# A change to a kernel

A Trainium2 kernel in Tile. Each change is traced through the code before it is run; then its result is given, and at the end why.

## The inputs

From the reference program:

~~~python
D_MODEL = 1024
BATCH = 1
SEQ = 256
DEPTH = 2
GRID_W = 64
CTX_LEN = 256
N_MIXERS = 4
EPS = 1e-6
ROPE_THETA = 10000.0
Q_BLOCK = 128
FNET_GROUPS = 8
FNET_GROUP_DIM = D_MODEL // FNET_GROUPS
DIFF_HEAD_DIM = 64
DIFF_HEADS = D_MODEL // (2 * DIFF_HEAD_DIM)
HGRN_EXPAND = 128
HGRN_HEADS = D_MODEL // HGRN_EXPAND
HGRN_HEAD_V = D_MODEL // HGRN_HEADS
HGRN_FORGET_DIM = HGRN_HEADS * HGRN_EXPAND
HGRN_CHUNK = 64
GQA_HEAD_DIM = 128
GQA_Q_HEADS = D_MODEL // GQA_HEAD_DIM
GQA_KV_HEADS = 2
GQA_GROUP = GQA_Q_HEADS // GQA_KV_HEADS
D_FF = -(-8 * D_MODEL // (3 * 256)) * 256
N_FNET_LAYERS = len(range(0, DEPTH, N_MIXERS))
N_DIFF_LAYERS = len(range(1, DEPTH, N_MIXERS))
N_HGRN_LAYERS = len(range(2, DEPTH, N_MIXERS))
N_GQA_LAYERS = len(range(3, DEPTH, N_MIXERS))
DEPTH_2 = 1
N_META = 16
MLA_HEADS = 8
MLA_NOPE = 128
MLA_ROPE = 64
MLA_V = 128
MLA_Q_RANK = 256
MLA_KV_RANK = 256
MLA_WIDTH = MLA_HEADS * MLA_V
ROPE_BASE = 10000.0
NA_HEADS = 16
NA_HEAD_DIM = 64
def setup_inputs(seed=0):
    out = dict(first_inputs(seed))
    for name, value in second_inputs(seed + 1).items():
        if name != "x":
            out[name + "_2"] = value
    return out
def setup_inputs(seed=0):
    import zlib
    import numpy as np
    out = dict(_drawn_inputs(seed))
    spreads = {}
    factors = {'fnet_b_out': 7.473,
     'diff_q_gain': 8.0,
     'diff_k_gain': 8.0,
     'diff_lambda': 2.975,
     'diff_subln_gain': 5.308,
     'norm_w_2': 5.962,
     'q_lat_norm_w_2': 8.0,
     'kv_lat_norm_w_2': 8.0,
     'mla_qn_w_2': 8.0,
     'mla_qpe_w_2': 8.0,
     'mla_kn_w_2': 8.0,
     'mla_kpe_w_2': 8.0,
     'na_q_norm_w_2': 8.0,
     'na_k_norm_w_2': 8.0,
     'na_meta_bias_2': 3.872}
    for name, (base, spread) in spreads.items():
        noise = np.random.default_rng([zlib.crc32(name.encode()), seed]).standard_normal(out[name].shape)
        drawn = base * np.exp(spread * noise) if base else spread * noise
        out[name] = jnp.asarray(drawn.astype(out[name].dtype))
    for name, factor in factors.items():
        out[name] = (out[name] * factor).astype(out[name].dtype)
    return out
~~~

## The kernel

This version passes the check below. Parts that the changes do not touch are left out, as marked.

~~~python
import math
from contextlib import ExitStack
import numpy as np
import concourse.bass as bass
import concourse.tile as tile
from concourse import mybir
F32 = mybir.dt.float32
F32R = mybir.dt.float32r
I32 = mybir.dt.int32
AF = mybir.ActivationFunctionType
ALU = mybir.AluOpType
AX = mybir.AxisListType
# ... lines 13 to 16 left out
T = 256
NM = 16
# ... lines 19 to 30 left out
BANKS = {"mm": 3, "aux": 2, "att": 3}
LAM_INIT = 0.8 - 0.6 * math.exp(-0.3 * 1)
MASKED = -1e30
ADA_PE = ((0, 1), (0, 0), (0, 2), (0, 4), (0, 5))
ADA_DVE = ((0, 3), (1, 0), (1, 1), (1, 2), (1, 3), (1, 4), (1, 5))
_t = np.arange(T)
PERM = (_t % 4) * GRID_W + _t // 4
def _fnet_tables():
    n = PERM[:, None].astype(np.float64)
    l = np.arange(129)[None, :].astype(np.float64)
# ... lines 41 to 45 left out
    d = np.arange(128, dtype=np.float64)
# ... lines 47 to 49 left out
    return (cs.reshape(2, 128, 260).transpose(1, 0, 2).astype(np.float32),
            dd.astype(np.float32))
def _rope_tables():
    f32 = np.float32
    inv = f32(10000.0) ** (-np.arange(16, dtype=f32) / f32(16))
# ... lines 55 to 58 left out
    inv = f32(10000.0) ** (-(np.arange(0, 64, 2, dtype=f32) / f32(64)))
    pos = np.concatenate([np.arange(NM), NM + PERM]).astype(f32)
    return diff, _rope_pair(pos[:, None] * inv[None, :])
def _rope_pair(ang):
    c, s = np.cos(ang).T, np.sin(ang).T
    return np.stack([np.concatenate([c, c, c, c]), np.concatenate([-s, s, -s, s])], axis=1).astype(np.float32)
def _selectors():
    p = np.arange(128)
    sel2 = np.zeros((128, 4, 32), np.float32)
    sel1 = np.zeros((128, 4, 32), np.float32)
    for i in range(4):
        sel2[p, i, 2 * i + p // 64] = 1.0 / 64
        sel1[:, i, i] = 1.0 / 128
# ... lines 72 to 90 stand in the diff
    def add(self, name, a):
        a = np.asarray(a, np.float32).reshape(128, -1)
        self.at[name] = (self.n, a.shape[1])
        self.parts.append(a)
        self.n += a.shape[1]
    def array(self):
        return np.ascontiguousarray(np.concatenate(self.parts, axis=1))
def _cols(v):
    return np.asarray(v).reshape(-1, 128).T
def _wt(w, f=128):
    k, n = w.shape
    return np.ascontiguousarray(w.reshape(k // 128, 128, n // f, f).transpose(2, 1, 0, 3))
def _halves(w):
    return np.ascontiguousarray(_wt(w).reshape(4, 2, 128, 2, 4, 128).transpose(3, 0, 2, 1, 4, 5).reshape(2, 4, 128, KT, 128))
def prepare(i):
# ... lines 106 to 109 left out
    a["xtok"] = np.ascontiguousarray(tok.reshape(4, 128, D).transpose(1, 0, 2))
    a["xT"] = np.ascontiguousarray(tok.T.reshape(KT, 128, 2 * T).transpose(1, 0, 2))
    a["metaT"] = np.ascontiguousarray(i["meta_tokens_2"].T.reshape(KT, 128, NM).transpose(1, 0, 2))
# ... lines 113 to 117 left out
    sw = np.concatenate([np.arange(32, 64), np.arange(32)])
    sw = np.concatenate([sw, 64 + sw])
    for n in ("q", "k"):
        g = i[f"diff_{n}_gain"][0].reshape(128)
# ... lines 122 to 135 left out
    v.add("lam", np.broadcast_to(i["diff_lambda"][0].reshape(1, 256), (128, 256)))
# ... lines 137 to 141 left out
    c.add("ident", np.eye(128))
# ... lines 143 to 146 left out
    a["back"] = np.concatenate([back2.reshape(128, -1), back1.reshape(128, -1)], axis=1)
    a["rope_d"], a["rope_m"] = rd, rm
    a["dft"] = np.concatenate([cs.reshape(128, -1), dd.reshape(128, -1)], axis=1)
    w = i["w_ada"].reshape(2, KT, 128, 6, D).transpose(0, 3, 1, 2, 4)
    a["ada_k"] = np.stack([w[l, ch] for l, ch in ADA_PE])
    w = np.concatenate([i["w_ada"][l][:, D * ch: D * ch + D] for l, ch in ADA_DVE], axis=1)
    a["ada_f"] = np.ascontiguousarray(w.T).reshape(len(ADA_DVE), KT, 128, D)
    a["cond_row"] = np.stack([i["c"][0], i["c_ctx"]]).reshape(1, 2, D)
# ... lines 155 to 166 left out
    w = i["w_uq_2"][0].reshape(256, 8, 192)
    a["uqn"], a["uqp"] = _wt(w[:, :, :128].reshape(256, D), 512), _wt(w[:, :, 128:].reshape(256, 512), 256)
    w = i["w_ukv_2"][0].reshape(256, 8, 256)
    a["ukn"], a["uv"] = _wt(w[:, :, :128].reshape(256, D), 512), _wt(w[:, :, 128:].reshape(256, D), 512)
# ... lines 171 to 179 left out
def both(*gens):
    gens = list(gens)
    while gens:
        for g in list(gens):
            if next(g, gens) is gens:
                gens.remove(g)
class Fill:
# ... lines 187 to 201 left out
    def rest(self):
        while self.step():
            pass
        assert self.wait is None
# ... lines 206 to 216 left out
class Weights:
# ... lines 218 to 225 left out
    def pump(self):
        nc = self.net.nc
        moved = True
        while moved:
            moved = False
            if self.n_split < self.n_dma and self.n_split <= self.cur + self.ahead:
                n = self.n_split
                key, ap = self.entries[n]
                if self.hl_used < self.hl_bufs:
                    shape = list(ap.shape)
                    cols = int(np.prod(shape[1:]))
# ... lines 237 to 254 left out
            if self.n_dma < len(self.entries) and self.raw_used < self.raw_bufs:
                n = self.n_dma
                key, ap = self.entries[n]
                cols = int(np.prod(ap.shape[1:]))
# ... lines 259 to 274 left out
class Net:
# ... lines 276 to 283 left out
        self.ps = pool("ps", space=PSUM)
# ... lines 285 to 333 left out
    def psum(self, shape, tag="mm"):
        t = self.ps.tile([128, 512], F32, tag=tag, name=tag, bufs=BANKS[tag])
        return t[: shape[0], : shape[1]]
    def mm3(self, out, a, b, first, last):
        mm = self.nc.tensor.matmul
        mm(out, a[0], b[0], start=first, stop=False)
        mm(out, a[0], b[1], start=False, stop=False)
        return mm(out, a[1], b[0], start=False, stop=last)
# ... lines 342 to 345 left out
    def put(self, dst, src):
        if len(dst) == 2:
            return self.split(dst[0], dst[1], src)
        return self.nc.scalar.copy(dst[0], src)
# ... lines 350 to 357 left out
    def cst(self, name):
        o, n = self.cat[name]
        return self.consts[:, o: o + n]
    def setup(self):
# ... lines 362 to 367 left out
        self.ones = keep.tile([128, 128], F32, name="ones")
# ... lines 369 to 393 left out
    def ada_pe(self, l, ch, tiles=(None,) * 8, tag="aux"):
        nc = self.nc
        ps = self.psum([128, 256], tag)
# ... lines 397 to 405 left out
        pt = self.psum([128, 256], tag)
        for q in range(2):
            nc.tensor.transpose(pt[:, 128 * q: 128 * q + 128], sb[:, 128 * q: 128 * q + 128], self.cst("ident"))
        bias = self.vec("b_ada").rearrange("p (l c k) -> p l c k", l=2, c=6)[:, l, ch]
# ... lines 410 to 416 left out
    def ada_dve(self, l, ch, f):
# ... lines 418 to 423 left out
        if f == KT - 1:
            bias = self.vec("b_ada").rearrange("p (l c k) -> p l c k", l=2, c=6)[:, l, ch]
# ... lines 426 to 450 left out
    def fnet(self):
        nc, ap = self.nc, self.ap
        with ExitStack() as es:
            p = es.enter_context(self.tc.tile_pool(name="fn", bufs=1, reuse_waits="tile"))
# ... lines 455 to 457 left out
            tmp = es.enter_context(self.tc.tile_pool(name="fnt", bufs=2, reuse_waits="tile"))
# ... lines 459 to 485 left out
            def seq_dft():
                for s in range(2):
                    for g in range(KT):
                        fs = slice(128 * g, 128 * g + 128)
                        ps = self.psum([128, 260])
                        for k in range(2):
                            self.mm3(ps, (xh[:, 2 * s + k, fs], xl[:, 2 * s + k, fs]),
                                     (cs[0][:, k], cs[1][:, k]), k == 0, k == 1)
                        if g % 2:
                            nc.scalar.copy(pr[:, g, s], ps)
# ... lines 496 to 503 left out
            yl = self.hp.tile([128, KT, 2 * T], F32R, tag="hl", name="yl")
            for g in range(KT):
                ph = tmp.tile([128, 2, 2, 130], F32R, tag="ph", name="ph")
                pl = tmp.tile([128, 2, 2, 130], F32R, tag="pl", name="pl")
                for s in range(2):
                    a = self.scl[:, 0, 0, g, s: s + 1]
                    src = pr[:, g, s].rearrange("p (c l) -> p c l", c=2)
                    nc.scalar.activation(ph[:, :, s], src, AF.Copy, scale=a)
# ... lines 512 to 514 left out
                up, dn = self.psum([128, 260]), self.psum([128, 260])
                for o, sin in ((up, 1), (dn, 2)):
                    self.mm3(o, (dd[0][:, 0], dd[1][:, 0]), pc[0], True, False)
                    self.mm3(o, (dd[0][:, sin], dd[1][:, sin]), pc[1], False, sin == 2)
# ... lines 519 to 521 left out
                for r, src in ((0, up.rearrange("p (s l) -> p s l", s=2)[:, :, 0:128]),
                               (2, dn.rearrange("p (s l) -> p s l", s=2)[:, :, 128:0:-1])):
                    src = src.rearrange("p s (r c) -> p s r c", r=2)
                    nc.scalar.copy(yv[0][:, :, r: r + 2], src)
# ... lines 526 to 531 left out
            for m in range(KT):
# ... lines 533 to 537 left out
                ps = self.psum([128, 512])
                for k in range(KT):
                    last = self.mm3(ps, (w[0][:, k], w[1][:, k]), (yh[:, k], yl[:, k]), k == 0, k == KT - 1)
                o = tmp.tile([128, 2 * T], F32, tag="fo", name="fo")
                for s in range(2):
                    act = nc.scalar.activation(o[:, T * s: T * s + T], ps[:, T * s: T * s + T], AF.Identity,
                                         bias=self.g1b[:, m, s: s + 1], scale=self.mod[:, 0, 2, m, s: s + 1])
# ... lines 545 to 567 left out
    def square(self, m, n):
        nc = self.nc
        nb = n // 128
# ... lines 571 to 578 left out
            return
        if m == LATE:
            self.sums = self.psum([128, 2 * nb], "aux")
            self.late = [self.acc]
        else:
            self.sum_tokens(self.sums, self.late.pop(0), m == LATE + 1, False)
        self.late.append(sq)
        if m == KT - 1:
            for t in self.late:
                self.sum_tokens(self.sums, t, False, t is sq)
    def sum_tokens(self, sums, sq, first, last):
        n = sq.shape[1]
        for b in range(0, n, 128):
# ... lines 592 to 604 stand in the diff
        rb = self.psum([128, n], "aux")
        for b in range(nb):
            nc.vector.tensor_scalar(dg[:p, b, :p], self.cst("ident")[:p, :p], r[:, b: b + 1], None, op0=ALU.mult)
            nc.tensor.matmul(rb[:, 128 * b: 128 * b + p], self.ones[:p, :], dg[:p, b, :p], start=True, stop=True)
        return rb
    def modulated(self, l, w, n, pool):
        nc = self.nc
        rb = self.token_scale(self.sums, n, pool)
        hh = self.hp.tile([128, KT, n], F32R, tag="hh", name="hh")
        hl = self.hp.tile([128, KT, n], F32R, tag="hl", name="hl")
        for s, m in ([(s, m) for s in range(n // T) for m in range(KT)] if w == 0 else
                     [(s, m) for m in range(KT) for s in range(n // T)]):
                ts = slice(T * s, T * s + T)
                t = pool.tile([128, T], F32, tag="modt", name="modt", bufs=2)
                sh = self.mod[:, l, 3 * w, m, s: s + 1]
                nc.vector.scalar_tensor_tensor(t, self.x[:, m, ts], self.scl[:, l, w, m, s: s + 1], rb[:, ts],
                                               op0=ALU.mult, op1=ALU.mult)
                nc.scalar.activation(hh[:, m, ts], t, AF.Identity, bias=sh)
                nc.vector.scalar_tensor_tensor(hl[:, m, ts], t, sh, hh[:, m, ts].bitcast(F32),
                                               op0=ALU.add, op1=ALU.subtract)
        return hh, hl
# ... lines 626 to 628 left out
    def row_sums(self, sq, rows, i, sel, first, last):
        n = sq.shape[1] // 4
        s = self.cst(sel)[:, 32 * i: 32 * i + 32]
        for b in range(4):
            self.nc.tensor.matmul(rows[32 * b: 32 * b + 32, :n], s, sq[:, n * b: n * b + n], start=first, stop=last)
    def row_zeros(self, pool, n):
        self.n_zeros += 1
        z = [pool.tile([128, 4, n], F32R, name=f"rz{self.n_zeros}{c}") for c in "hl"]
# ... lines 637 to 639 left out
    def token_sums(self, sq, sums, first):
        for b in range(2):
            self.nc.tensor.matmul(sums[:, 2 * b: 2 * b + 2], sq[:, 128 * b: 128 * b + 128], self.half_mean,
                                  start=first and b == 0, stop=False)
    def row_scales(self, rows, n, z, pool, rq=None, e=None):
        nc = self.nc
        n //= 4
        w = n + (8 if rq is not None else 0)
        r = pool.tile([128, 136], F32, tag="rsc", name="rsc", bufs=1)[:, :w]
        if e is None:
# ... lines 650 to 653 left out
        for b in range(4):
            ps = slice(32 * b, 32 * b + 32)
            self.split(z[0][ps, b, :n], z[1][ps, b, :n], r[ps, :n])
        if rq is not None:
            nc.vector.tensor_copy(rq, r[:, n:])
    def spread(self, back, i, z, n, tag="aux"):
        rb = self.psum([128, n], tag)
        for c in range(2):
            self.nc.tensor.matmul(rb.rearrange("p (b t) -> p b t", b=4), back[:, i], z[c][:, :, : n // 4],
                                  start=(c == 0), stop=(c == 1))
        return rb
# ... lines 665 to 685 left out
    def diff_qk(self, pair):
        nc, p = self.nc, self.dp
        h = self.h
        for n, f, N in (("q", 0, T), ("k", KT, 2 * T)):
            raw = p.tile([128, 2, N], F32, tag=n + "raw", name=n + "raw", bufs=2)
            for i in range(2):
                w = self.w.get(("qk", f + 2 * pair + i))
                ps = self.psum([128, N])
                for k in range(KT):
                    self.mm3(ps, (w[0][:, k], w[1][:, k]), (h[0][:, k, :N], h[1][:, k, :N]), k == 0, k == KT - 1)
                if n == "q":
                    if i == 0:
                        self.flush()
                        rows = self.psum([128, 136], "aux")
# ... lines 700 to 707 left out
    def diff_rope(self, n, pair, raw):
# ... lines 709 to 716 left out
        if n == "q":
            for i in range(2):
                hl = self.qk[n, 2 * pair + i] = self.two(p, [128, T], n, 4)
# ... lines 720 to 725 left out
    def diff_scaled(self, pair, raw):
        nc = self.nc
        for i in range(2):
            rb = self.spread(self.back2, i, self.zk, 2 * T)
# ... lines 730 to 732 left out
            hl = self.qk["k", 2 * pair + i] = self.two(self.dp, [128, 2 * T], "k", 4)
# ... lines 734 to 741 left out
    def diff_v(self, c):
# ... lines 743 to 748 left out
        for t in range(4):
            ps = self.psum([128, 256])
            tk = slice(128 * t, 128 * t + 128)
# ... lines 752 to 758 left out
    def diff_scores(self, h, qt):
        nc, p, tmp = self.nc, self.dp, self.tmp
        q, k, r = self.qk["q", h], self.qk["k", h], self.rq[h // 2][:, h % 2, qt]
        qs = slice(128 * qt, 128 * qt + 128)
        P = p.tile([128, 2, 512], F32, tag="P", name="P", bufs=2)
# ... lines 764 to 776 left out
    def diff_turn(self, h, qt, P):
# ... lines 778 to 780 left out
        pt = self.psum([128, 512], "att")
        for k in range(4):
            self.nc.tensor.transpose(pt[:, 128 * k: 128 * k + 128], P[:, 0, 128 * k: 128 * k + 128], self.cst("ident"))
        qs = slice(128 * qt, 128 * qt + 128)
        self.put([w[:, :, qs] for w in self.wT], pt.rearrange("p (k q) -> p k q", k=4))
    def diff_attend(self, h):
        nc = self.nc
        ps = self.psum([128, T], "att")
        v = self.v[h // 2]
        es = slice(128 * (h % 2), 128 * (h % 2) + 128)
# ... lines 791 to 794 left out
    def diff_heads(self):
        P = {}
        for u in range(18):
            h, qt = u // 2, u % 2
# ... lines 799 to 813 left out
    def diff_normed(self, h0, h1):
        nc, tmp = self.nc, self.tmp
# ... lines 816 to 820 left out
        for h in range(h0, h1):
            rb = self.spread(self.back1, h - h0, self.zo, T)
# ... lines 823 to 841 left out
    def diff(self):
        nc = self.nc
        with ExitStack() as es:
            self.dp = es.enter_context(self.tc.tile_pool(name="df", bufs=1, reuse_waits="tile"))
            self.zk, self.zo = (self.row_zeros(self.dp, n) for n in (128, 64))
            with self.tc.tile_pool(name="dfm", bufs=2, reuse_waits="tile") as mp:
                self.diff_tables(mp)
                self.h = self.modulated(1, 0, 2 * T, mp)
            self.tmp = es.enter_context(self.tc.tile_pool(name="dft", bufs=2, reuse_waits="tile"))
# ... lines 851 to 867 left out
        ps = []
# ... lines 869 to 879 left out
        nc.scalar.activation(g, g, AF.Silu, bias=b[:, 0:1])
        nc.vector.scalar_tensor_tensor(g, u, b[:, 1:2], g, op0=ALU.add, op1=ALU.mult)
        self.split(hid[0][:, j], hid[1][:, j], g)
    def ffn_hidden(self, l, j, jj, n, h, hid, tmp):
        nc = self.nc
        ps = []
        for f in (j, NJ + j):
            w = self.w.get(("in", l, f))
            o = self.psum([128, n])
            for k in range(KT):
                self.mm3(o, (w[0][:, k], w[1][:, k]), (h[0][:, k, :n], h[1][:, k, :n]), k == 0, k == KT - 1)
            ps.append(o)
        sg = tmp.tile([128, 512], F32, tag="sg", name="sg")[:, :n]
        self.mark_act = nc.scalar.activation(sg, ps[0], AF.Silu)
        nc.vector.tensor_tensor(sg, sg, ps[1], op=ALU.mult)
        self.mark = self.split(hid[0][:, jj], hid[1][:, jj], sg)
    def ffn_out(self, l, m, k0, pieces, n, hid, last):
        nc = self.nc
        ps = self.psum([128, n])
        nk = sum(c for _, c in pieces)
        done = 0
        for s, c in pieces:
            w = self.w.get(("out", l, m, k0 + s))
            for k in range(c):
                self.last = self.mm3(ps, (w[0][:, k], w[1][:, k]), (hid[0][:, s + k], hid[1][:, s + k]),
                         done == 0, done == nk - 1)
                done += 1
        for s in range(n // T):
            ts = slice(T * s, T * s + T)
            self.mark = nc.vector.scalar_tensor_tensor(self.x[:, m, ts], ps[:, ts], self.mod[:, l, 5, m, s: s + 1],
                                           self.x[:, m, ts], op0=ALU.mult, op1=ALU.add)
        if last and l:
            self.weighted(self.x[:, m, :T], self.vec("normw2")[:, m: m + 1], self.h[0][:, m, NM: NM + T],
                          self.h[1][:, m, NM: NM + T])
        if last:
            self.square(m, n if l else 2 * T)
    def ffn0(self):
        n = 2 * T
        with ExitStack() as es:
            p = es.enter_context(self.tc.tile_pool(name="ff0", bufs=1, reuse_waits="tile"))
            tmp = self.tmp = es.enter_context(self.tc.tile_pool(name="fft0", bufs=2, reuse_waits="tile"))
            h = self.modulated(0, 1, n, tmp)
            self.filler(self.ada_pe(0, 5, (None,) * 8, "mm"))
            side = self.ada_steps([(1, c) for c in range(6)])
            hid = [p.tile([128, 11, n], F32R, name=f"hid{c}") for c in "hl"]
            for half in range(2):
                for jj in range(11):
                    self.ffn_hidden(0, 11 * half + jj, jj, n, h, hid, tmp)
                    for _ in range(1 + half if jj else 0):
                        next(side, None)
                for m in range(KT):
                    for _ in range(1 + half):
                        next(side, None)
                    self.ffn_out(0, m, 11 * half, ((0, 6), (6, 5)), n, hid, half)
# ... lines 934 to 937 left out
    def ffn1(self):
        with ExitStack() as es:
            p = es.enter_context(self.tc.tile_pool(name="ff1", bufs=1, reuse_waits="tile"))
            tmp = self.tmp = es.enter_context(self.tc.tile_pool(name="fft1", bufs=2, reuse_waits="tile"))
            hid = [p.tile([128, NJ, T], F32R, name=f"hid{c}") for c in "hl"]
            rb = p.tile([128, T], F32, name="rb1")
            self.nc.scalar.copy(rb, self.token_scale(self.sums, T, tmp))
            self.urgent = self.mark_scale
            for j in range(NJ):
                self.ffn_raw_hidden(j, rb, hid, tmp)
# ... lines 948 to 951 left out
    def project(self, f, c0, n, tag="mm"):
        w = self.w.get(("w2", f))
        ps = self.psum([128, n], tag)
        for k in range(KT):
            self.mm3(ps, (w[0][:, k], w[1][:, k]), (self.h[0][:, k, c0: c0 + n], self.h[1][:, k, c0: c0 + n]),
                     k == 0, k == KT - 1)
        return ps
    def two(self, pool, shape, tag, bufs):
        return [pool.tile(shape, F32R, tag=tag + c, name=tag + c, bufs=bufs) for c in "hl"]
    def back_setup(self):
# ... lines 962 to 965 left out
        nc.scalar.copy(back, braw)
        self.back2, self.back1 = (back[:, o: o + 512].rearrange("p (g q) -> p g q", g=4) for o in (0, 512))
    def meta_setup(self):
        nc, keep = self.nc, self.keep
        self.meta = keep.tile([128, KT, NM], F32, name="meta")
        nc.gpsimd.dma_start(self.meta, self.ap["metaT"])
        with self.tc.tile_pool(name="ms", bufs=1, reuse_waits="tile") as p:
            sq = p.tile([128, KT, NM], F32, name="msq")
            nc.scalar.activation(sq, self.meta, AF.Square)
            acc = p.tile([128, NM], F32, name="macc")
            nc.vector.tensor_reduce(acc, sq.rearrange("p k t -> p t k"), axis=AX.X, op=ALU.add)
            sums = self.psum([128, 2], "aux")
            self.sum_tokens(sums, acc, True, True)
            rb = self.token_scale(sums, NM, p)
            nc.vector.tensor_tensor(self.meta, self.meta, self.vec("normw2").unsqueeze(2).to_broadcast([128, KT, NM]), op=ALU.mult)
            nc.vector.tensor_tensor(self.meta, self.meta, rb.unsqueeze(1).to_broadcast([128, KT, NM]), op=ALU.mult)
    def weighted(self, x, w, hi, lo):
        self.nc.scalar.activation(hi, x, AF.Copy, scale=w)
        self.nc.vector.scalar_tensor_tensor(lo, x, w, hi.bitcast(F32), op0=ALU.mult, op1=ALU.subtract)
    def second_input(self):
        self.h = hh, hl = self.two(self.hq, [128, KT, 288], "h2", 1)
        for o in (0, 272):
# ... lines 988 to 1001 stand in the diff
            for b in range(4):
                o = c0 + n // 4 * b
                nc.gpsimd.tensor_copy(e[32 * b: 32 * b + 32, : n // 4], eb[32 * b: 32 * b + 32, o: o + n // 4])
    def new_rows(self, n):
        self.flush()
        return self.psum([128, n // 4], "aux")
    def raw_tile(self, ps, raw, sums, args):
        nc = self.nc
        n = ps.shape[1]
        self.flush()
        nc.scalar.copy(raw, ps)
        sq = self.keep.tile([128, 512], F32, tag="sq", name="sq", bufs=NSQ)[:, :n]
        nc.scalar.activation(sq, raw, AF.Square)
        self.late_sums.append((sums, (sq,) + args))
    def scaled(self, rows, n, then, *args, e=None):
        self.later.append((self.scales, (rows, n, then, args, e)))
    def scales(self, rows, n, then, args, e):
        self.row_scales(rows, n, self.z, self.tmp, e=e)
        self.later.append((then, args + (self.z,)))
    def swap_halves(self, dst, src):
        for b in range(4):
            self.nc.gpsimd.dma_start(dst[32 * b: 32 * b + 32], src[32 * (b ^ 1): 32 * (b ^ 1) + 32])
    def mla_setup(self):
# ... lines 1025 to 1029 left out
        for c, n in ((0, ""), (1, "s")):
            nc.vector.tensor_scalar(self.qpe_cg[:, c], self.kpe_cg[:, c, NM:], self.vec("qpe" + n), f,
                                    op0=ALU.mult, op1=ALU.mult)
            nc.vector.tensor_scalar(self.kpe_cg[:, c], self.kpe_cg[:, c], self.vec("kpe" + n), None, op0=ALU.mult)
        self.qkw = self.sp.tile([128, 2], F32, name="qkw")
        for c, (a, b, f) in enumerate((("qnw", "knw", f), ("naq", "nak", 0.125))):
            nc.vector.scalar_tensor_tensor(self.qkw[:, c: c + 1], self.vec(a), f, self.vec(b), op0=ALU.mult, op1=ALU.mult)
    def raws(self, name, k):
        return self.sp.tile([128, 4, 272 if name == "raw1" else 288], F32, tag=name, name=name, bufs=2 if name == "raw1" else 1)[:, :k]
    def mla_latents(self):
        nc, p, tmp = self.nc, self.mp, self.tmp
# ... lines 1041 to 1054 left out
    def latents_scaled(self, qk, pe, z):
# ... lines 1056 to 1060 left out
        for g, (dst, w, c0) in enumerate(((self.ql, "qlw", NM), (self.kv, "kvw", 0))):
            rb = self.spread(self.back1, g, z, n)
            for c in range(2):
                t = self.keep.tile([128, 512], F32, tag="sq", name="sq", bufs=NSQ)[:, : n - c0]
                nc.vector.scalar_tensor_tensor(t, qk[:, 2 * g + c, c0: n], self.vec(w)[:, c: c + 1], rb[:, c0:],
                                               op0=ALU.mult, op1=ALU.mult)
                self.split(dst[0][:, c], dst[1][:, c], t)
        rb = self.spread(self.back1, 2, z, n)
# ... lines 1069 to 1071 left out
        nc.vector.tensor_tensor(self.kpe[0] if MS else a, a, rb, op=ALU.mult)
        if not MS:
            self.split(self.kpe[0], self.kpe[1], a)
    def gates_mla(self, j):
        ps = self.project(5 + j, NM, T)
# ... lines 1077 to 1080 left out
    def gates_na(self, j):
        yield lambda: j in self.y
        ps = self.project(29 + j, NM, T)
# ... lines 1084 to 1087 left out
    def gated_silu(self, j, ps):
        nc = self.nc
        u = self.keep.tile([128, 512], F32, tag="sq", name="sq", bufs=NSQ)[:, :T]
        nc.vector.tensor_tensor(u, ps, self.rb, op=ALU.mult)
        nc.scalar.activation(self.gate[:, j], u, AF.Tanh, scale=0.5)
        nc.vector.scalar_tensor_tensor(self.gate[:, j], self.gate[:, j], 1.0, u, op0=ALU.add, op1=ALU.mult)
    def up(self, name, A, x, c0, n, i):
# ... lines 1095 to 1097 left out
        ps = self.psum([128, n])
        for k in range(2):
            self.mm3(ps, (w[0][:, k, 128 * i: 128 * i + 128], w[1][:, k, 128 * i: 128 * i + 128]),
                     (x[0][:, k, c0: c0 + n], x[1][:, k, c0: c0 + n]), k == 0, k == 1)
        return ps
    def mla_qn(self, A):
        nc, sp, tmp = self.nc, self.sp, self.tmp
# ... lines 1105 to 1114 left out
    def qn_scaled(self, A, raw, z):
        nc, sp = self.nc, self.sp
        for i in range(4):
            rb = self.spread(self.back1, i, z, T)
            q = self.whole(sp, [128, T], "q2" + "hl"[i % 2], 5) if MS else self.two(sp, [128, T], "q2", 5)
            t = q[0] if MS else self.keep.tile([128, 512], F32, tag="sq", name="sq", bufs=NSQ)[:, :T]
            nc.vector.scalar_tensor_tensor(t, raw[:, i, :T], self.qkw[:, 0:1], rb, op0=ALU.mult, op1=ALU.mult)
# ... lines 1122 to 1124 left out
    def mla_qp(self, A):
        nc, p, tmp = self.nc, self.mp, self.tmp
# ... lines 1127 to 1139 left out
    def qp_scaled(self, A, raw, z):
        nc, p = self.nc, self.mp
        for i in range(2):
            a = raw[:, i, :T]
            rb = self.spread(self.back2, i, z, T)
            q = self.qpe[2 * A + i] = self.whole(p, [128, T], "qpe", 3) if MS else self.two(p, [128, T], "qpe", 3)
            nc.vector.tensor_tensor(q[0] if MS else a, a, rb, op=ALU.mult)
            if not MS:
                self.split(q[0], q[1], a)
    def mla_kn(self, A):
        nc, sp, tmp = self.nc, self.sp, self.tmp
# ... lines 1151 to 1161 left out
    def kn_scaled(self, A, raw, z):
        nc, sp = self.nc, self.sp
        n = 272
        for i in range(4):
            rb = self.spread(self.back1, i, z, n)
            k = self.whole(sp, [128, 288], "k2" + "hl"[i % 2], 5) if MS else self.two(sp, [128, 288], "k2", 5)
            t = k[0][:, :n] if MS else self.keep.tile([128, 512], F32, tag="sq", name="sq", bufs=NSQ)[:, :n]
            nc.vector.tensor_tensor(t, raw[:, i, :n], rb, op=ALU.mult)
# ... lines 1170 to 1172 left out
    def mla_v(self, A):
        sp = self.sp
        w = self.w.get(("uv", A))
        for half in range(2):
            if A:
                yield lambda: len(self.y) > 1 + 2 * half
            v = self.whole(sp, [128, 3, 256], "v2" + "hl"[half], 3) if MA else self.two(sp, [128, 3, 256], "v2", 3)
            cs = slice(256 * half, 256 * half + 256)
            for t, (c0, m) in enumerate(((0, NM), (NM, 128), (NM + 128, 128))):
                ps = self.psum([128, 256])[:m]
                for k in range(2):
                    self.mm3(ps, (self.kv[0][:, k, c0: c0 + m], self.kv[1][:, k, c0: c0 + m]),
                             (w[0][:, k, cs], w[1][:, k, cs]), k == 0, k == 1)
                self.put([x[:m, t] for x in v], ps)
                self.flush()
            self.v2[2 * A + half] = v
            yield 18 * MM
    def softmax2(self, P, sm):
        nc = self.nc
        nc.vector.reciprocal(sm[:, 2:3], sm[:, 1:2])
        nc.vector.tensor_scalar(P, P, sm[:, 2:3], None, op0=ALU.mult)
    def mla_scores(self, h, qt):
        nc = self.nc
        qs = slice(128 * qt, 128 * qt + 128)
        q, k, qp, kp = self.q2[h], self.k2[h], self.qpe[h // 2], self.kpe
        r = slice(64 * (h % 2), 64 * (h % 2) + 64)
        n = 272
        ps = self.psum([128, n], "att")
        self.mm(ps, [x[:, qs] for x in q], [x[:, :n] for x in k], True, False)
        self.mm(ps, [x[r, qs] for x in qp], [x[r] for x in kp], False, True)
        P = self.mp.tile([128, 272], F32, tag="P2", name="P2", bufs=4)
        sm = self.tmp.tile([128, 4], F32, tag="sm2", name="sm2", bufs=4)
        nc.vector.tensor_reduce(sm[:, 0:1], ps, axis=AX.X, op=ALU.max, negate=True)
# ... lines 1206 to 1226 stand in the diff
        ps = self.psum([128, T], "att")
        v = self.v2[h // 2]
        es = slice(128 * (h % 2), 128 * (h % 2) + 128)
        for k in (1, 2, 0):
            r = slice(0, 128 if k else NM)
            self.mm(ps, [x[r, k, es] for x in v], [w[r, k] for w in W], k == 1, k == 0)
        self.gated(h, ps, self.sp)
    def gated(self, j, ps, pool):
        t = self.keep.tile([128, 512], F32, tag="acc", name="acc")[:, :T]
        self.nc.vector.scalar_tensor_tensor(t, ps, 0.5, self.gate[:, j % KT], op0=ALU.mult, op1=ALU.mult)
        y = self.two(pool, [128, T], "y", 8)
        self.split(y[0], y[1], t)
        self.y[j] = y
    def mla_heads(self):
        P, W = {}, {}
        for u in range(10):
            if u < 8:
                yield lambda: u in self.k2 and u in self.q2 and u // 2 in self.qpe
                P[u] = []
                for qt in range(2):
                    P[u].append(self.mla_scores(u, qt))
                    yield MFILL[u // 4][0]
            if u > 1:
                yield lambda: (u - 2) // 2 in self.v2 and self.gm > u - 2
                self.mla_attend(u - 2, W.pop(u - 2))
                yield MFILL[1][1]
            if 1 <= u < 9:
                W[u - 1] = self.mla_turn(P.pop(u - 1))
                yield MFILL[1][1]
    def na_qk(self, N):
        nc, sp, tmp = self.nc, self.sp, self.tmp
        raw = {"q": self.raws("raw1", 4), "k": self.raws("raw2", 4)}
        for i in range(4):
            for n, f, c0, N_ in (("q", 13, NM, T), ("k", 21, 0, 288)):
                ps = self.project(f + 4 * N + i, c0, N_)
# ... lines 1262 to 1270 left out
    def na_scaled(self, N, n, raw, N_, z):
        nc, sp = self.nc, self.sp
        for i in range(4):
            rb = self.spread(self.back2, i, z, N_)
            if not NS:
                t = self.keep.tile([128, 512], F32, tag="sq", name="sq", bufs=NSQ)[:, :N_]
            d = self.whole(sp, [128, N_], n + "2" + "hl"[i % 2], 5) if NS else self.two(sp, [128, N_], n + "2", 5)
            if NS:
                t = d[0]
            if n == "q":
                nc.vector.scalar_tensor_tensor(t, raw[:, i, :N_], self.qkw[:, 1:2], rb, op0=ALU.mult, op1=ALU.mult)
            else:
                nc.vector.tensor_tensor(t, raw[:, i, :N_], rb, op=ALU.mult)
            (self.q2 if n == "q" else self.k2)[8 + 4 * N + i] = d
            if not NS:
                self.split(d[0], d[1], t)
    def na_v(self, c):
# ... lines 1288 to 1302 stand in the diff
    def na_scores(self, hd, half, bias):
        nc = self.nc
# ... lines 1305 to 1335 stand in the diff
        for u in range(18):
            j = u // 2
# ... lines 1338 to 1344 stand in the diff
            if u > 1 and u % 2 == 1:
                yield lambda: 4 + (j - 1) // 2 in self.v2 and self.gn >= j
                self.na_attend(j - 1, (W.pop(u - 3), W.pop(u - 2)))
                yield NFILL[min(u // 8, 1)][1]
            if 1 <= u < 17:
                W[u - 1] = self.na_turn(u - 1, P.pop(u - 1))
                yield NFILL[min(u // 8, 1)][1]
    def out2(self, b):
        nc = self.nc
        k0, n = ((0, 8), (8, 4), (12, 4))[b]
        if b < 2:
            yield lambda: len(self.y) >= k0 + n
        for m in range(KT):
            if m * n % 8 == 0:
                w = self.w.get(("wo", b, m * n // 8))
            ps = self.psum([128, T])
            for k in range(n):
                j = m * n % 8 + k
                self.mm3(ps, (w[0][:, j], w[1][:, j]), self.y[k0 + k], k == 0, k == n - 1)
# ... lines 1364 to 1367 left out
    def second(self):
        nc, tc = self.nc, self.tc
        with ExitStack() as es:
            self.sp = es.enter_context(tc.tile_pool(name="s2", bufs=1, reuse_waits="tile"))
            self.tmp = es.enter_context(tc.tile_pool(name="s2t", bufs=2, reuse_waits="tile"))
            self.q2, self.k2, self.qpe, self.v2, self.y, self.later, self.late_sums = {}, {}, {}, {}, {}, [], []
            self.gm = self.gn = 0
            self.z = self.row_zeros(self.sp, 72)
            self.gate = self.x[:, :, T:]
            fill = Fill(*(self.second_part(part) for part in BESIDE.split()))
            with tc.tile_pool(name="mla", bufs=1, reuse_waits="tile") as self.mp:
                self.mla_latents()
                for part in SECOND.split():
# ... lines 1381 to 1391 stand in the diff
    def run(self, upto=None):
        with ExitStack() as es:
            with self.tc.tile_pool(name="hp", bufs=1) as self.hp:
                with self.tc.tile_pool(name="aw", bufs=1) as self.aw:
                    self.aw_bufs = 6
                    self.fnet()
                    if upto == "fnet":
                        return
                    self.ffn0()
                if upto == "ffn0":
                    return
                self.diff()
                if upto == "diff":
                    return
                self.hq = es.enter_context(self.tc.tile_pool(name="hp2", bufs=1, side="right", reuse_waits="tile"))
# ... lines 1407 to 1410 left out
def kernel(**inputs):
# ... lines 1412 to 1421 left out
    r = run_bass_kernel_spmd(nc, [{f"in_{n}": np.ascontiguousarray(a) for n, a in arrays.items()}], core_ids=[0])
    got = r.results[0]["out"]
    out = np.empty((1, T, D), np.float32)
    out[0, PERM] = got.transpose(2, 1, 0).reshape(T, D)
    return out
~~~

## The check

Each version is built for the chip and then run in the instruction-level simulator with its race detector on. The run must end, and the outputs must be finite and agree with the reference within bounds. A version can fail by a data race, a semaphore race, a deadlock, NaN or inf, wrong values, a read of memory that it has not written, or a refusal by the build. The simulator fills memory that was never written with NaN and refuses most reads of bytes that still belong to an earlier tile. Tile gives a tile its slot at its first write; tiles of one tag take their slots in the order in which the code first writes them, while other ready work may be reordered; a deadlock over slots is found when the kernel is built. The race detector takes semaphore waits and drains, with what follows from them, as order. Queue order serves between TensorE's matmuls and transposes, except in the row-tile case below; on another engine it does not order a compute instruction's write after an earlier compute instruction's read, whatever the distance. It also counts as data races, when nothing orders them, two engines on one PSUM bank and 32-partition quadrant, reads included; two matmuls from different row tiles of one tiling mode into one bank and quadrant; and two Pool instructions in which different Q7 cores both read or both write the same 16 partitions, the cores being counted from each operand's start partition. A wait on an engine's compute instruction covers its earlier compute instructions. Most reads of SBUF or PSUM bytes last written under another tensor's name are refused, padding included.

## Change 1, to the kernel above

~~~diff
--- before.py
+++ after.py
@@ -72,19 +72,19 @@
     back = [np.tile((s > 0).transpose(2, 1, 0), (4, 1, 1)).astype(np.float32) for s in (sel2, sel1)]
     return sel2, sel1, back[0], back[1]
 def _na_bias(rel, meta):
-    out = np.full((16, 2, 128, 176), MASKED, np.float32)
+    out = np.full((16, 2, 128, 192), MASKED, np.float32)
     for half in range(2):
         q = 128 * half + np.arange(128)
-        k = 96 * half + np.arange(160)
+        k = 80 * half + np.arange(176)
         qr, qc, kr, kc = (q % 4)[:, None], (q // 4)[:, None], (k % 4)[None, :], (k // 4)[None, :]
         c0 = np.clip(qc - 8, 0, GRID_W - 16)
         inside = (kc >= c0) & (kc < c0 + 16)
         vals = rel[:, kr - qr + 7, np.where(inside, kc - qc + 15, 0)]
         o = 16 * (1 - half)
-        out[:, half, :, o: o + 160] = np.where(inside, vals, np.float32(MASKED))
-        o = 160 * half
+        out[:, half, :, o: o + 176] = np.where(inside, vals, np.float32(MASKED))
+        o = 176 * half
         out[:, half, :, o: o + 16] = meta[:, None, :]
-    return np.ascontiguousarray(out.reshape(8, 2, 2, 128, 176).transpose(0, 3, 2, 1, 4))
+    return np.ascontiguousarray(out.reshape(8, 2, 2, 128, 192).transpose(0, 3, 2, 1, 4))
 class Pack:
     def __init__(self):
         self.parts, self.at, self.n = [], {}, 0
@@ -592,13 +592,11 @@
             p = min(n, 128)
             self.nc.tensor.matmul(sums[:p, b // 64: b // 64 + 2], sq[:, b: b + p], self.mean,
                                   start=first and b == 0, stop=last and b + p == n)
-    def token_scale(self, sums, n, pool, r=None):
+    def token_scale(self, sums, n, pool):
         nc = self.nc
         nb = (n + 127) // 128
         p = min(n, 128)
-        if r is None:
-            r = pool.tile([128, 4], F32, tag="tsr", name="tsr")
-        r = r[:p, :nb]
+        r = pool.tile([128, 4], F32, tag="tsr", name="tsr")[:p, :nb]
         nc.vector.tensor_scalar(r, sums[:p, : 2 * nb].rearrange("p (b c) -> p b c", c=2)[:, :, 0], EPS, None, op0=ALU.add)
         self.mark_scale = self.rsqrt(r, r, pool).ins
         dg = self.keep.tile([128, 512], F32, tag="sq", name="sq", bufs=NSQ).rearrange("p (b t) -> p b t", b=4)
@@ -988,14 +986,20 @@
             self.split(hh[:, :, o: o + NM], hl[:, :, o: o + NM], self.meta)
     def second_scales(self):
         nc, sp = self.nc, self.sp
-        self.rt = sp.tile([128, 4], F32, name="rt")
-        rb = self.token_scale(self.sums, T, self.tmp, self.rt)
-        self.rb = sp.tile([128, T], F32, name="rb")
+        rb = self.token_scale(self.sums, T, self.tmp)
+        r = sp.tile([128, 288], F32, name="rb")
+        self.rb = r[:, NM: NM + T]
+        nc.gpsimd.memset(r, 1.0)
         eb = self.keep.tile([128, 512], F32, tag="sq", name="eb", bufs=NSQ)[:, :288]
         nc.gpsimd.memset(eb, EPS)
         nc.scalar.copy(self.rb, rb)
         nc.scalar.activation(eb[:, NM: NM + T], rb, AF.Square, scale=EPS ** -0.5)
         nc.vector.reciprocal(eb[:, NM: NM + T], eb[:, NM: NM + T])
+        self.rt = sp.tile([128, 4], F32, name="rt")
+        ps = self.psum([96, 6], "aux")
+        for t in range(3):
+            nc.tensor.matmul(ps[:, 2 * t: 2 * t + 2], r[0:1, 96 * t: 96 * t + 96], self.ones[0:1, 0:2], start=True, stop=True)
+        nc.vector.tensor_copy(self.rt[:96, :3], ps.rearrange("p (t c) -> p t c", c=2)[:, :, 0])
         self.e = {}
         for c0, n in ((0, 272), (NM, T), (0, 288)):
             e = self.e[n] = sp.tile([128, 72], F32, name=f"e{n}")
@@ -1206,21 +1210,17 @@
         nc.scalar.activation(P, ps, AF.Exp, bias=sm[:, 0:1], accum_out=sm[:, 1:2])
         self.softmax2(P, sm)
         return P
-    def turn(self, PP, cols, dst):
+    def mla_turn(self, PP):
         nc = self.nc
         pt = self.psum([128, 512], "att")
         pm = self.psum([128, T], "att")[:NM]
         for qt in range(2):
-            m, t = cols[qt]
             for k in range(2):
                 nc.tensor.transpose(pt[:, T * k + 128 * qt: T * k + 128 * qt + 128],
-                                    PP[qt][:, t + 128 * k: t + 128 * k + 128], self.cst("ident"))
-            nc.tensor.transpose(pm[:, 128 * qt: 128 * qt + 128], PP[qt][:, m: m + NM], self.cst("ident"))
-        return pt.rearrange("p (k q) -> p k q", k=2), pm
-    def mla_turn(self, PP):
-        pt, pm = self.turn(PP, ((0, NM), (0, NM)), None)
+                                    PP[qt][:, NM + 128 * k: NM + 128 * k + 128], self.cst("ident"))
+            nc.tensor.transpose(pm[:, 128 * qt: 128 * qt + 128], PP[qt][:, :NM], self.cst("ident"))
         W = (self.whole if MA else self.two)(self.sp, [128, 3, T], "PTh" if MA else "PT", 1)
-        self.put([w[:, 1:3] for w in W], pt)
+        self.put([w[:, 1:3] for w in W], pt.rearrange("p (k q) -> p k q", k=2))
         self.put([w[:NM, 0] for w in W], pm)
         return W
     def mla_attend(self, h, W):
@@ -1288,15 +1288,16 @@
         sp = self.sp
         if c == 3:
             yield lambda: len(self.y) > 11
-        v = sp.tile([128, 3, 256], F32, tag="v2" + "hl"[c % 2], name="nav", bufs=3)
+        v = sp.tile([128, 3, 256], F32, tag="v2" + "hl"[c % 2], name="nav", bufs=3)[:96]
         w = [self.w.get(("nv", c, s), s) for s in range(2)]
-        for t, (c0, m) in enumerate(((0, NM), (NM, 128), (NM + 128, 128))):
-            ps = self.psum([128, 256])[:m]
+        for t in range(3):
+            ps = self.psum([96, 256])
+            tk = slice(96 * t, 96 * t + 96)
             for k in range(KT):
                 x = w[k // 4]
-                self.mm3(ps, (self.h[0][:, k, c0: c0 + m], self.h[1][:, k, c0: c0 + m]),
+                self.mm3(ps, (self.h[0][:, k, tk], self.h[1][:, k, tk]),
                          (x[0][:, k % 4], x[1][:, k % 4]), k == 0, k == KT - 1)
-            self.nc.scalar.activation(v[:m, t], ps, AF.Copy, scale=self.rt[:, t - 1: t] if t else 1.0)
+            self.nc.scalar.activation(v[:, t], ps, AF.Copy, scale=self.rt[:, t: t + 1])
             self.flush()
             yield 3 * KT * MM
         self.v2[4 + c] = v
@@ -1305,31 +1306,33 @@
         q, k = self.q2[8 + hd // 2], self.k2[8 + hd // 2]
         r = slice(64 * (hd % 2), 64 * (hd % 2) + 64)
         qs = slice(128 * half, 128 * half + 128)
-        ks = slice(112 * half, 112 * half + 176)
-        ps = self.psum([128, 176], "att")
+        ks = slice(96 * half, 96 * half + 192)
+        ps = self.psum([128, 192], "att")
         self.mm(ps, [x[r, qs] for x in q], [x[r, ks] for x in k], True, True)
-        n = self.na_n[half] = self.na_n[half] + 1
-        P = self.na_p[half][n % len(self.na_p[half])]
+        p = self.npool.tile([128, 192], F32, tag="P2", name="P2", bufs=5)
         sm = self.tmp.tile([128, 4], F32, tag="sm2", name="sm2", bufs=4)
-        p = P[:, 96 * half: 96 * half + 176]
         nc.vector.tensor_tensor_reduce(p, ps, bias[:, half, hd % 2], -1.0, -MASKED, ALU.add, ALU.min, sm[:, 0:1])
         nc.scalar.activation(p, p, AF.Exp, bias=sm[:, 0:1], scale=-1.0, accum_out=sm[:, 1:2])
         self.softmax2(p, sm)
-        return P
+        return p
     def na_turn(self, hd, PP):
-        pt, pm = self.turn(PP, ((0, NM), (T, 0)), None)
+        pt = self.psum([96, 512], "att").rearrange("p (h k q) -> p h k q", h=2, k=2)
+        for half in range(2):
+            for k in range(2):
+                self.nc.tensor.transpose(pt[:, half, k], PP[half][:, 96 * k: 96 * k + 96], self.cst("ident"))
         PT = self.sp.tile([128, 3, T], F32, tag="PT" + "hl"[hd % 2], name="PTn", bufs=1)
-        self.nc.scalar.copy(PT[:, 1:3], pt)
-        self.nc.scalar.copy(PT[:NM, 0], pm)
+        PT = PT.rearrange("p k q -> p (k q)")[:96, :512].rearrange("p (h k q) -> p h k q", h=2, k=2)
+        self.nc.scalar.copy(PT, pt)
         return PT
     def na_attend(self, j, W):
         ps = self.psum([128, T], "att")
-        for k in (1, 2, 0):
-            r = slice(0, 128 if k else NM)
-            for c in range(2):
-                es = slice(64 * (2 * (j % 2) + c), 64 * (2 * (j % 2) + c) + 64)
-                self.nc.tensor.matmul(ps[64 * c: 64 * c + 64], self.v2[4 + j // 2][r, k, es], W[c][r, k],
-                                      start=(k == 1), stop=(k == 0))
+        for half in range(2):
+            for k in range(2):
+                for c in range(2):
+                    es = slice(64 * (2 * (j % 2) + c), 64 * (2 * (j % 2) + c) + 64)
+                    self.nc.tensor.matmul(ps[64 * c: 64 * c + 64, 128 * half: 128 * half + 128],
+                                          self.v2[4 + j // 2][:, half + k, es], W[c][:, half, k],
+                                          start=(k == 0), stop=(k == 1))
         self.gated(8 + j, ps, self.npool)
     def na_heads(self):
         P, W = {}, {}
@@ -1338,7 +1341,7 @@
             if u < 16:
                 if u % 2 == 0:
                     yield lambda: 8 + j in self.k2
-                    bias = self.npool.tile([128, 2, 2, 176], F32, tag="bias", name="bias", bufs=2)
+                    bias = self.npool.tile([128, 2, 2, 192], F32, tag="bias", name="bias", bufs=2)
                     self.nc.gpsimd.dma_start(bias, self.ap["na_bias"][j])
                 P[u] = [self.na_scores(u, half, bias) for half in range(2)]
                 yield NFILL[u // 8][0]
@@ -1381,11 +1384,6 @@
                     run(self.second_part(part))
                 fill.beside(self.mla_heads())
             self.npool = es.enter_context(tc.tile_pool(name="na", bufs=1, reuse_waits="tile"))
-            self.na_p = [[self.npool.tile([128, 272], F32, name=f"nap{half}{n}") for n in range(3 - half)] for half in range(2)]
-            self.na_n = [0, 0]
-            for half in range(2):
-                for t in self.na_p[half]:
-                    nc.gpsimd.memset(t, 0.0)
             fill.beside(self.na_heads())
             fill.rest()
             run(self.out2(2))
~~~

### Trace

1. The hunks in order.
- `_na_bias`: host table widens from 176 to 192 columns; 176 key columns start at `80 * half`, meta columns at `176 * half`.
- `token_scale`: loses the `r` argument; `r` is always a `tsr` tile.
- `second_scales`: tile `rb` becomes `[128, 288]`, memset to 1.0 on GpSimd; `self.rb` is columns 16 to 272. Three new matmuls into an `aux` bank `[96, 6]`, then a VectorE copy into `self.rt[:96, :3]`.
- `turn` is folded into `mla_turn`; two `att` banks as before.
- `na_v`: `v` is sliced `[:96]`; three blocks of 96 tokens; `mm` bank `[96, 256]`; scale `self.rt[:, t: t + 1]`.
- `na_scores`: 192 keys from `96 * half`; `p` from tag `P2` in `npool`, `bufs=5`.
- `na_turn`: one `att` bank `[96, 512]`, four transposes, one ScalarE copy into tag `PTh`/`PTl`.
- `na_attend`: eight matmuls with K = 96 into `ps` quarters.
- `na_heads`: `bias` tile 192 wide.
- `second`: `na_p` tiles, `na_n` and their memsets removed.

2. Does the bias table match the keys? `self.h` holds meta at 0 to 16, tokens at 16 to 272, meta again at 272 to 288 (`for o in (0, 272)`). Half 0: `ks` = 0:192, meta then tokens 0 to 175; the table has meta at 0:16 and `k = 0 + arange(176)` at 16:192. Half 1: `ks` = 96:288, tokens 80 to 255 then meta; the table has `k = 80 + arange(176)` at 0:176 and meta at 176:192. Windows: half 0 has `qc` up to 31, `c0` up to 23, `kc` below 39, and `kc` reaches 43; half 1 has `c0` at least 24, and `kc` starts at 20. Every window is covered.

3. `token_scale`: `meta_setup`, `modulated` and `ffn1` never passed `r`. `second_scales` passes `self.tmp`; `r` is written by `tensor_scalar` before `r[:, b: b + 1]` is read. Nothing reads `tsr` after return.

4. `second_scales`, tile `r`. `nc.gpsimd.memset(r, 1.0)` writes all 288 columns, then `nc.scalar.copy(self.rb, rb)` overwrites 16:272; both go through one tile, so Tile orders them. The neighbouring Pool instruction `nc.gpsimd.memset(eb, EPS)` writes another tile from partition 0, so each core keeps its own 16 partitions. `gated_silu` reads `self.rb` at width 256, unchanged.

5. The new matmuls. t = 0, 1, 2 read `r[0:1, 0:96]`, `[96:192]`, `[192:288]` as lhsT with K = 1, M = 96, and `self.ones[0:1, 0:2]` as rhs; the output is `ps[0:96, 2t: 2t+2]`. Each has `start=True`; the Trainium skill, PSUM — Partial Sum Buffer, states that this clears written-bits and leaves data, so columns 0:2 survive the later starts. `aux` has 2 banks: `sums` is released after the `tensor_scalar`, `rb` after its two ScalarE readers, so `ps` finds a slot. The copy takes columns 0, 2, 4 into `self.rt[:96, :3]`. Partitions 96 to 127 of `rt`, and column 3, receive no write under that name.

6. `na_v`: do the operands of the evacuation agree? `v` is `sp.tile([128, 3, 256], ...)[:96]`, so `v[:, t]` is `[96, 256]`. `ps = self.psum([96, 256])` returns `t[:96, :256]`. The scale is `self.rt[:, t: t + 1]`, and `self.rt = sp.tile([128, 4], F32, name="rt")` is never sliced where it is stored; only the copy's destination carries `[:96, :3]`. For t = 0, 1 and 2 the scale is `[128, 1]` on a 96-partition instruction. In the old code the pointer scale appeared only with m = 128, and the 16-row block used the immediate 1.0, so input and scale always had equal partition counts; `token_scale` likewise slices `r[:p, :nb]` before using it as a pointer. The Trainium skill, SBUF — State Buffer, states that an instruction carries a single active-channel count for its operands, so a 128-partition scale beside a 96-partition input and output has no encoding as written. The builder's handling of the mismatch is not printed. Should the instruction be emitted with the scale pattern as given, it names partitions 96 to 127 of `rt`, which step 5 found unwritten. The first `na_v` call, at t = 0, already carries the fault.

7. `na_v` values. Token block t covers `self.h` columns 96t to 96t + 96, up to 288, all written by `weighted` and the meta splits. Meta columns get scale 1.0 from the memset, matching the old immediate. Rows and scales line up on partitions 0 to 95.

8. `mla_turn`: old `cols` was `((0, NM), (0, NM))`, giving `t = NM`, `m = 0`; the new slices `NM + 128 * k` and `:NM` are those numbers.

9. Do five `P2` slots suffice? `P[u]` takes two tiles, freed by `na_turn` in trip u + 1. Trip 0 writes tiles 1, 2; trip 1 writes 3, 4, then turns 1, 2; trip 2 writes 5, 6 with 3, 4 live and 1, 2 freed by a turn already traced; trip 15 writes 31, 32 before 29, 30 are turned. At most four are live. The old arrangement also held five tiles (3 + 2), of 272 columns. Per partition: 5 × 768 = 3840 B against 5440 B, and `bias` grows 2 × 256 B, so `npool` shrinks. With the memsets gone, `tensor_tensor_reduce` writes all 192 columns of `p` before the Exp reads them, so no zero padding is needed.

10. `na_turn`. Each transpose takes `[128, 96]` and gives `[96, 128]` at columns 256·half + 128·k of one bank; four fill 512 columns. The copy writes `PT[:96, :512]` of a 768-column tile, exactly what `W[c][:, half, k]` reads. Slots: `PTh` from heads 0, 2 and `PTl` from 1, 3, one slot each; at u = 3 `na_attend(0)` pops W[0], W[1] before `na_turn(2)` writes `PTh`. At u = 2, `na_turn(1)` writes `PTl`, which is free. The loop order is untouched.

11. `na_attend`. Half 0 uses v blocks 0, 1 (columns 0:192), half 1 blocks 1, 2 (96:288), equal to `ks`. Order per half: (k0,c0) start on partitions 0:64, (k0,c1) start on 64:128, then both k1 accumulate. c0 and c1 write different quadrants, and half 0's groups end before half 1's start clears the bits. Both inputs of every matmul start at partition 0, so no two row tiles meet in the bank. `gated` reads 256 columns, all written.

12. Weighing. Steps 2 to 5 and 7 to 11 close. Step 6 does not: `scale=self.rt[:, t: t + 1]` spans 128 partitions against 96, on every schedule. The mismatch is static and is met while the kernel is built, before any simulation, so a refusal by the build is expected first. A read of unwritten `rt` partitions ranks second, reached only if the build accepts the operand.

Verdict before the run: the build refuses it (chance of passing: 10 in 100).

### Result

The version was refused by the build.

~~~text
AssertionError: activation scale partition size mismatch: AP[0] has 128 partitions, AP[1] has 96 partitions
  line 1408, in run: self.second()
  line 1384, in second: run(self.second_part(part))
  line 175, in run: for _ in gen:
  line 1300, in na_v: self.nc.scalar.activation(v[:, t], ps, AF.Copy, scale=self.rt[:, t: t + 1])
~~~

## Trying a fix

Step 6 found this fault. The message's AP[0] with 128 partitions is `self.rt[:, t: t + 1]`, and AP[1] with 96 is the `na_v` operand cut to 96 rows by `[:96]` and `self.psum([96, 256])`. The scale must name the same 96 partitions, which are the ones `second_scales` writes.

~~~diff
--- before.py
+++ after.py
@@ -1298,5 +1298,5 @@
                 self.mm3(ps, (self.h[0][:, k, tk], self.h[1][:, k, tk]),
                          (x[0][:, k % 4], x[1][:, k % 4]), k == 0, k == KT - 1)
-            self.nc.scalar.activation(v[:, t], ps, AF.Copy, scale=self.rt[:, t: t + 1])
+            self.nc.scalar.activation(v[:, t], ps, AF.Copy, scale=self.rt[:96, t: t + 1])
             self.flush()
             yield 3 * KT * MM
~~~

The scale, input and output now all have 96 partitions, and every scale value read is written by the copy into `self.rt[:96, :3]`. The values, bias windows and slot counts agree with the trace. The remaining risk is a fault that the refusal hid, in `na_scores`, `na_turn` or `na_attend`, which had not been built: a left-out line, a row-tile collision in a bank, or a `PTh`/`PTl` slot. That risk is moderate to small. Chance of passing: 77 in 100.

The patched version passed the check.

The run confirms the patch: the whole changed kernel builds, has no reported race and gives values within the bounds. It shows nothing of a chip, on which the patched version was not run. The one-slice edit cures the fault, adds no order and gives up no part of the change. The printed lines show no second pointer scale with this slip. No run tested a single hunk alone, so none is proven separately.

## Why change 1 failed

The rule comes from the message: the per-partition scale of an activation must span as many partitions as the operand it is compared with. The Trainium skill, SBUF — State Buffer, agrees with it: an instruction carries one active-channel count for its operands.

Before the change the unsliced `self.rt[:, t - 1: t]` was protected by `if t else 1.0`: the pointer met only blocks with m = 128, and the 16-row block took the immediate.

On a chip. The build refuses this version, so no program exists and nothing reaches a chip.

The trace in hindsight. Step 6 decided it, by the real cause. It left open how the builder treats the mismatch, and step 12 expected a refusal without a printed line for it; the message settles that the builder asserts. The second-ranked fault, a read of unwritten partitions of `rt`, was never reached, and the patched version cannot meet it in `na_v` because of `[:96]`. Steps 5, 7 and 10 leaned on left-out lines; the pass of the patched version is consistent with steps 2 to 5 and 7 to 11.

To carry over. When a change alters the partition count of an activation's input and output, compare it with the partition count of the pointer scale as sliced at the point of use; a slice on the line that writes the scale tile does not carry over to the stored tile.
